# Final RMSNorm of the first token tile shared between the Vector and Scalar engines, with its store reordered

A Trainium2 kernel in raw Bass, reviewed for correctness before it was run.

## The reference

~~~python
import jax, jax.numpy as jnp
from jax import lax
import numpy as np
D_MODEL = 1024
BATCH = 1
SEQ = 256
DEPTH = 2
N_MEM = 256
BRANCH_WIDTH = 512
N_BRANCH = 3
MLA_HEADS = 8
MLA_NOPE = 64
MLA_ROPE = 32
MLA_QK = MLA_NOPE + MLA_ROPE
MLA_V = BRANCH_WIDTH // MLA_HEADS
Q_RANK = 384
KV_RANK = 256
ROPE_THETA = 10000.0
Q_BLOCK = 128
SG_CHUNK = 128
SG_GROUPS = 4
SG_WIDTH = BRANCH_WIDTH
X_HEADS = 4
X_HEAD_DIM = BRANCH_WIDTH // X_HEADS
D_FF = 2688
N_EXPERTS = 8
TOP_K = 2
D_FF_EXPERT = 3584
N_DENSE = (DEPTH + 1) // 2
N_MOE = DEPTH // 2
EPS = 1e-6
P_DQ = Q_RANK
P_DKV = KV_RANK
P_KR = MLA_ROPE
P_SG = 2 * SG_WIDTH
P_XQ = X_HEADS * X_HEAD_DIM
P_GATE = N_BRANCH * D_MODEL
P_TOTAL = P_DQ + P_DKV + P_KR + P_SG + P_XQ + P_GATE
SPLITS = [P_DQ, P_DQ + P_DKV, P_DQ + P_DKV + P_KR, P_DQ + P_DKV + P_KR + P_SG,
          P_DQ + P_DKV + P_KR + P_SG + P_XQ]
kernel_name = 'hybrid_mla_sgmlp_mem_moe_encoder'
def rmsnorm(x, g):
    xf = x.astype(jnp.float32)
    y = xf * lax.rsqrt(jnp.mean(xf * xf, axis=-1, keepdims=True) + EPS)
    return (y * g.astype(jnp.float32)).astype(x.dtype)
def rope(t, positions):
    r = t.shape[-1]
    inv_freq = 1.0 / (ROPE_THETA ** (jnp.arange(0, r, 2, dtype=jnp.float32) / r))
    ang = positions.astype(jnp.float32)[..., None] * inv_freq
    cos = jnp.cos(ang)[:, :, None, :]
    sin = jnp.sin(ang)[:, :, None, :]
    tf = t.astype(jnp.float32)
    t1, t2 = tf[..., : r // 2], tf[..., r // 2:]
    out = jnp.concatenate([t1 * cos - t2 * sin, t1 * sin + t2 * cos], axis=-1)
    return out.astype(t.dtype)
def mla_branch(c_q_raw, c_kv_raw, k_r_raw, positions, g_q, g_kv, w_uq, w_uk, w_uv):
    b, s, _ = c_q_raw.shape
    c_q = rmsnorm(c_q_raw, g_q)
    q = (c_q @ w_uq).reshape(b, s, MLA_HEADS, MLA_QK)
    q = jnp.concatenate([q[..., :MLA_NOPE], rope(q[..., MLA_NOPE:], positions)], axis=-1)
    q = q * (MLA_QK ** -0.5)
    c_kv = rmsnorm(c_kv_raw, g_kv)
    k_nope = (c_kv @ w_uk).reshape(b, s, MLA_HEADS, MLA_NOPE)
    v = (c_kv @ w_uv).reshape(b, s, MLA_HEADS, MLA_V)
    k_rope = rope(k_r_raw[:, :, None, :], positions)
    k = jnp.concatenate([k_nope, jnp.broadcast_to(k_rope, (b, s, MLA_HEADS, MLA_ROPE))], axis=-1)
    qb = q.reshape(b, s // Q_BLOCK, Q_BLOCK, MLA_HEADS, MLA_QK).transpose(1, 0, 2, 3, 4)
    def attend(q_blk):
        sc = jnp.einsum('bqhd,bkhd->bhqk', q_blk, k).astype(jnp.float32)
        pr = jax.nn.softmax(sc, axis=-1).astype(v.dtype)
        return jnp.einsum('bhqk,bkhd->bqhd', pr, v)
    o = lax.map(attend, qb)
    return o.transpose(1, 0, 2, 3, 4).reshape(b, s, MLA_HEADS * MLA_V)
def spatial_gating_branch(z, g_v, w_s, b_s):
    b, s, _ = z.shape
    z = jax.nn.gelu(z)
    u, v = z[..., :SG_WIDTH], z[..., SG_WIDTH:]
    v = rmsnorm(v, g_v)
    vc = v.reshape(b, s // SG_CHUNK, SG_CHUNK, SG_GROUPS, SG_WIDTH // SG_GROUPS)
    sg = jnp.einsum('gij,bnjgc->bnigc', w_s, vc) + b_s.T[None, None, :, :, None]
    return u * sg.reshape(b, s, SG_WIDTH)
def memory_branch(q_raw, mem_n, w_mkv):
    b, s, _ = q_raw.shape
    q = q_raw.reshape(b, s, X_HEADS, X_HEAD_DIM) * (X_HEAD_DIM ** -0.5)
    kv = mem_n @ w_mkv
    m = kv.shape[1]
    k = kv[..., :BRANCH_WIDTH].reshape(b, m, X_HEADS, X_HEAD_DIM)
    v = kv[..., BRANCH_WIDTH:].reshape(b, m, X_HEADS, X_HEAD_DIM)
    sc = jnp.einsum('bshd,bmhd->bhsm', q, k).astype(jnp.float32)
    pr = jax.nn.softmax(sc, axis=-1).astype(v.dtype)
    return jnp.einsum('bhsm,bmhd->bshd', pr, v).reshape(b, s, BRANCH_WIDTH)
def swiglu(h, w1, w3, w2):
    return (jax.nn.silu(h @ w1) * (h @ w3)) @ w2
def moe_swiglu(h, w_router, w1, w3, w2):
    logits = (h @ w_router).astype(jnp.float32)
    top_v, top_i = lax.top_k(logits, TOP_K)
    wts = jax.nn.softmax(top_v, axis=-1)
    combine = jnp.sum(jax.nn.one_hot(top_i, N_EXPERTS, dtype=jnp.float32) * wts[..., None], axis=-2)
    combine = combine.astype(h.dtype)
    out = jnp.zeros_like(h)
    for e in range(N_EXPERTS):
        out = out + combine[..., e:e + 1] * swiglu(h, w1[e], w3[e], w2[e])
    return out
def setup_inputs(seed: int = 0) -> dict:
    key = jax.random.key(seed)
    ks = iter(jax.random.split(key, 40))
    f32 = jnp.float32
    def nrm(shape, fan_in):
        return jax.random.normal(next(ks), shape, f32) * (fan_in ** -0.5)
    def gain(shape):
        return 1.0 + 0.02 * jax.random.normal(next(ks), shape, f32)
    x = jax.random.normal(next(ks), (BATCH, SEQ, D_MODEL), f32)
    mem = jax.random.normal(next(ks), (BATCH, N_MEM, D_MODEL), f32)
    positions = jnp.broadcast_to(jnp.arange(SEQ, dtype=jnp.int32), (BATCH, SEQ))
    return {
        'x': x,
        'mem': mem,
        'positions': positions,
        'g_mix': gain((DEPTH, D_MODEL)),
        'w_in': nrm((DEPTH, D_MODEL, P_TOTAL), D_MODEL),
        'g_q': gain((DEPTH, Q_RANK)),
        'g_kv': gain((DEPTH, KV_RANK)),
        'w_uq': nrm((DEPTH, Q_RANK, MLA_HEADS * MLA_QK), Q_RANK),
        'w_uk': nrm((DEPTH, KV_RANK, MLA_HEADS * MLA_NOPE), KV_RANK),
        'w_uv': nrm((DEPTH, KV_RANK, MLA_HEADS * MLA_V), KV_RANK),
        'g_sg': gain((DEPTH, SG_WIDTH)),
        'w_s': nrm((DEPTH, SG_GROUPS, SG_CHUNK, SG_CHUNK), SG_CHUNK),
        'b_s': gain((DEPTH, SG_GROUPS, SG_CHUNK)),
        'g_mem': gain((D_MODEL,)),
        'w_mkv': nrm((DEPTH, D_MODEL, 2 * BRANCH_WIDTH), D_MODEL),
        'w_br': nrm((DEPTH, N_BRANCH, BRANCH_WIDTH, D_MODEL), BRANCH_WIDTH),
        'b_gate': 0.02 * jax.random.normal(next(ks), (DEPTH, N_BRANCH, D_MODEL), f32),
        'w_out': nrm((DEPTH, D_MODEL, D_MODEL), D_MODEL),
        'g_ffn': gain((DEPTH, D_MODEL)),
        'dense_w1': nrm((N_DENSE, D_MODEL, D_FF), D_MODEL),
        'dense_w3': nrm((N_DENSE, D_MODEL, D_FF), D_MODEL),
        'dense_w2': nrm((N_DENSE, D_FF, D_MODEL), D_FF),
        'w_router': nrm((N_MOE, D_MODEL, N_EXPERTS), D_MODEL),
        'moe_w1': nrm((N_MOE, N_EXPERTS, D_MODEL, D_FF_EXPERT), D_MODEL),
        'moe_w3': nrm((N_MOE, N_EXPERTS, D_MODEL, D_FF_EXPERT), D_MODEL),
        'moe_w2': nrm((N_MOE, N_EXPERTS, D_FF_EXPERT, D_MODEL), D_FF_EXPERT),
        'g_final': gain((D_MODEL,)),
    }
def reference(x, mem, positions, g_mix, w_in, g_q, g_kv, w_uq, w_uk, w_uv, g_sg, w_s, b_s,
              g_mem, w_mkv, w_br, b_gate, w_out, g_ffn, dense_w1, dense_w3, dense_w2,
              w_router, moe_w1, moe_w3, moe_w2, g_final):
    b, s, d = x.shape
    mem_n = rmsnorm(mem, g_mem)
    for l in range(DEPTH):
        h = rmsnorm(x, g_mix[l])
        p = h @ w_in[l]
        c_q, c_kv, k_r, z_sg, q_x, gate_logits = jnp.split(p, SPLITS, axis=-1)
        y_a = mla_branch(c_q, c_kv, k_r, positions, g_q[l], g_kv[l], w_uq[l], w_uk[l], w_uv[l])
        y_b = spatial_gating_branch(z_sg, g_sg[l], w_s[l], b_s[l])
        y_c = memory_branch(q_x, mem_n, w_mkv[l])
        ys = jnp.stack([y_a, y_b, y_c], axis=2)
        yd = jnp.einsum('bsnw,nwd->bsnd', ys, w_br[l])
        gates = jax.nn.sigmoid(gate_logits.reshape(b, s, N_BRANCH, d) + b_gate[l])
        x = x + jnp.sum(gates * yd, axis=2) @ w_out[l]
        h = rmsnorm(x, g_ffn[l])
        if l % 2 == 0:
            j = l // 2
            x = x + swiglu(h, dense_w1[j], dense_w3[j], dense_w2[j])
        else:
            j = l // 2
            x = x + moe_swiglu(h, w_router[j], moe_w1[j], moe_w3[j], moe_w2[j])
    return rmsnorm(x, g_final)
_drawn_inputs = setup_inputs
def setup_inputs(seed=0):
    import zlib
    import numpy as np
    out = dict(_drawn_inputs(seed))
    spreads = {}
    factors = {'g_q': 6.596,
     'g_kv': 5.954,
     'g_sg': 9.946,
     'g_mem': 8.0,
     'b_gate': 4.501,
     'g_final': 7.881,
     'b_s': 7.286,
     'g_ffn': 3.768}
    for name, (base, spread) in spreads.items():
        noise = np.random.default_rng([zlib.crc32(name.encode()), seed]).standard_normal(out[name].shape)
        drawn = base * np.exp(spread * noise) if base else spread * noise
        out[name] = __import__('jax').numpy.asarray(drawn.astype(out[name].dtype))
    for name, factor in factors.items():
        out[name] = (out[name] * factor).astype(out[name].dtype)
    return out
~~~

## The kernel before

This version passed the check below.

Parts that the change does not touch are left out, as marked.

~~~python
import itertools
from contextlib import ExitStack
import numpy as np
import concourse.bass as bass
from concourse import mybir
F32 = mybir.dt.float32
F32R = mybir.dt.float32r
I32 = mybir.dt.int32
U32 = mybir.dt.uint32
ALU = mybir.AluOpType
ACT = mybir.ActivationFunctionType
AX_X = mybir.AxisListType.X
P = 128
CAP = 128
RAW = 7
MIX_RAW = 3
SPLIT = 3
EARLY = 4
SLOT = 2048
HALF = 512
EPS = 1e-6
TWO_PI = 6.283185307179586
# ... lines 23 to 140 left out
PER_FILL = 18
# ... lines 142 to 169 left out
def build(nc, x, mem, positions, g_mix, w_in, g_q, g_kv, w_uq, w_uk, w_uv, g_sg, w_s, b_s, g_mem,
          w_mkv, w_br, b_gate, w_out, g_ffn, dense_w1, dense_w3, dense_w2, w_router, moe_w1, moe_w3,
          moe_w2, g_final, out):
    DEPTH, D, PT = w_in.shape
    SEQ = x.shape[1]
    QR, KVR = g_q.shape[1], g_kv.shape[1]
    SG = g_sg.shape[1]
    G = w_s.shape[1]
    NBR, BW = w_br.shape[1], w_br.shape[2]
    NOPE, ROPE, H, XH = 64, 32, 8, 4
    QK = NOPE + ROPE
    FD, FE, NE = dense_w1.shape[2], moe_w1.shape[3], moe_w1.shape[1]
    T, KD = SEQ // P, D // P
    KB = BW // P
    FCD, FCM = FD // P, FE // P
    BD, BM = 2, 4
    ND, NM = -(-FCD // BD), FCM // BM
    W = SLOT // KD
    assert T == 2 and KD == 8 and W == 256 and NM * BM == FCM and NM % 2 == 1
    C_KV, C_SG = QR, QR + KVR + ROPE
    C_XQ = C_SG + 2 * SG
    C_GATE = C_XQ + BW
    JOBS = NE * (-(-SEQ // CAP))
    QS, XS = QK ** -0.5, (BW // XH) ** -0.5
    steps = mixer_steps(H, XH)
    groups = plan_psum(DEPTH, H, XH, FCD, NM)
    with ExitStack() as ctx:
        def sb(name, shape, dt=F32):
            return ctx.enter_context(nc.sbuf_tensor(name, shape, dt))
        def sem(name):
            return ctx.enter_context(nc.semaphore(name))
        banks = [ctx.enter_context(nc.psum_tensor(f"bank{i}", [P, HALF], F32)) for i in range(8)]
# ... lines 202 to 276 left out
        gated_tmp = sgv[:, :].rearrange("p (t c) -> p t c", t=T)
        gate_rows = [cqkv[:, h, 0:HALF] for h in range(2)] + [pbuf[:, h * HALF:(h + 1) * HALF] for h in range(2)]
        vec_rows = sgv[0:n_vec, 0:P]
        gain_rows = cqkv[0:KD, 0, 0:P]
# ... lines 281 to 283 left out
        next_memT = [v[:, :, :, :].rearrange("p n k s -> p (n k) s") for v in yT]
        silu_m, g32_m = sgv[:, 0:HALF], sgv[:, HALF:]
        gated_m = [v[:, :, 0:2, :].rearrange("p n a s -> p n (a s)") for v in yT]
        hselT = [v[:, :, 2:4, :].rearrange("p n a s -> p n (a s)") for v in yT]
        row_in_slot = cqkv[:, :, :].rearrange("p t c -> p (t c)")[:, 0:D]
        y_slot = mv[:, :, :].rearrange("p t c -> p (t c)")
        rows_out = pbuf[:, :].rearrange("p (t c) -> p t c", t=T)
        picked = [hn, rows_out]
        zeros = qxT[:, 0, :]
        first_sel = pT_flat[:, 0:T * CAP].rearrange("p (t s) -> p t s", t=T)
# ... lines 294 to 297 left out
        rows_by_slot = nc.dram_tensor("rows_by_slot", [JOBS, CAP, D], F32, kind="Internal").ap()
        y_by_slot = nc.dram_tensor("y_by_slot", [JOBS, CAP, D], F32, kind="Internal").ap()
        router = [v[:, :, :, :].rearrange("p n k s -> p (n k s)")[:, 0:KD * P].rearrange("p (k e) -> p k e", k=KD)
                  for v in yT]
        logT = qxT[0:NE, 0, :]
        gf_row = mkT[:, :, :].rearrange("p k s -> p (k s)")
        gain_row = gf_row
        at, c_of = 0, {}
        for name, n in (("mix", DEPTH * KD), ("ffn", DEPTH * KD), ("q", DEPTH * 3),
# ... lines 307 to 321 left out
        gf_in = sem("gf_in")
        stored = sem("stored")
        raw_in = [sem(f"raw_in{i}") for i in range(RAW)]
        hi_ready = sem("hi_ready")
# ... lines 326 to 336 left out
        lat_inv = sem("lat_inv")
        vn_ready = sem("vn_ready")
        yb_ready = sem("yb_ready")
        q_ready = sem("q_ready")
        k_ready = sem("k_ready")
        max_ready = sem("max_ready")
        prob_ready = sem("prob_ready")
        tanh_ready = sem("tanh_ready")
        merged = sem("merged")
        silu_ready = sem("silu_ready")
        gap_ready = sem("gap_ready")
        gap_exp = sem("gap_exp")
        mask_ready = sem("mask_ready")
        flag_ready = sem("flag_ready")
        zeroed = sem("zeroed")
        zeros_made = sem("zeros_made")
        gain_row_in = sem("gain_row_in")
        rows_scaled = sem("rows_scaled")
        slots_known = sem("slots_known")
        dispatched = sem("dispatched")
        slots_moved = sem("slots_moved")
        picked_in = sem("picked_in")
        x_summed = sem("x_summed")
        ey_hi = sem("ey_hi")
        cur_ready = sem("cur_ready")
        sel_ready = sem("sel_ready")
        router_hi = sem("router_hi")
        router_lo = sem("router_lo")
        y_hi = sem("y_hi")
        y_final = sem("y_final")
        def rows(w, c0, c1, r0=0, r1=None):
            r1 = w.shape[0] if r1 is None else r1
            return w[r0:r1, c0:c1].rearrange("(k p) c -> p k c", p=P)
        pieces, nth_piece = [], {}
        turn = 0
        def piece(key, slots, *parts, split=True, slot=None):
            nonlocal turn
            n_split = sum(1 for p in pieces if p[3] is not None)
            if slot is None:
                slot = turn % slots
                turn += 1
            nth_piece[key] = len(pieces)
            pieces.append((key, slot, parts, n_split if split else None))
        for l in range(DEPTH):
            wi, hk = w_in[l], D // 2
            def mixer_piece(key, *parts, **how):
                piece(key, MIX_RAW, *parts, **how)
            for n in range(2 if l == 0 else 0):
                mixer_piece(("mk", l, n), rows(w_mkv[l], n * W, (n + 1) * W))
            for k in range(2):
                piece(("mv", l, k), RAW if l else MIX_RAW, rows(w_mkv[l], BW, 2 * BW, k * hk, (k + 1) * hk))
            turn = turn if l == 0 else 0
            half_q = H * QK // 2
            mixer_piece(("uq", l, 0), rows(w_uq[l], 0, half_q), split=False, slot=RAW - 2)
            mixer_piece(("ukv", l), rows(w_uk[l], 0, H * NOPE), rows(w_uv[l], 0, BW), split=False, slot=RAW - 1)
            for name, c0, c1 in (("cq", 0, C_KV), ("ckv", C_KV, C_SG), ("sv", C_SG + SG, C_XQ)):
                for k in range(2):
                    mixer_piece((name, l, k), rows(wi, c0, c1, k * hk, (k + 1) * hk))
            for name, c0 in (("su", C_SG), ("qx", C_XQ)):
                for n in range(2):
                    mixer_piece((name, l, n), rows(wi, c0 + n * W, c0 + (n + 1) * W))
            mixer_piece(("uq", l, 1), rows(w_uq[l], half_q, 2 * half_q), split=False)
            for n in (1, 2, 0):
                for half in range(2):
                    c0 = C_GATE + n * D + half * HALF
                    for k in range(2):
                        mixer_piece(("gate", l, n, half, k), rows(wi, c0, c0 + HALF, k * hk, (k + 1) * hk))
                    mixer_piece(("br", l, n, half), rows(w_br[l, n], half * HALF, (half + 1) * HALF))
            for n in range(2):
                for k in range(2):
                    mixer_piece(("out", l, n, k), rows(w_out[l], n * HALF, (n + 1) * HALF, k * hk, (k + 1) * hk))
            turn = 0
            if l % 2 == 0:
# ... lines 410 to 437 left out
        PER_E = len(items["loop"])
        HEAD = len(head_items)
        assert PER_E % RAW == 0 and PER_E % SPLIT == 0 and len(items["over"]) == PER_E
        at = {phase: {key: i for i, key in enumerate(order)} for phase, order in items.items()}
        first = {"head": 0, "loop": HEAD, "last": HEAD + PER_E * (NE - 1), "over": PER_E * NE}
        assert first["last"] + len(items["last"]) == first["over"]
        for n in range(HEAD + EARLY):
            key = items["head"][n] if n < HEAD else items["loop"][n - HEAD]
            piece(("e", DEPTH - 1, n), RAW, e_source(*key, 0))
        e_base = [16 * sum(len(p[2]) for p in pieces if p[1] == s and p[0][0] != "e") for s in range(RAW)]
        def times(phase, j):
            return PER_E * j if phase in ("loop", "over") else 0
        def raw_wait(eng, n):
            s = pieces[n][1]
            eng.wait_ge(raw_in[s], 16 * sum(len(p[2]) for p in pieces[:n + 1] if p[1] == s))
        def floats(n):
            return sum(src.shape[1] * src.shape[2] for src in pieces[n][2])
# ... lines 455 to 472 left out
        def gate_row_count(l, n):
            return 16 * (2 * l + n) if n else 16 * (l + 1)
        N_SQ, n = [T], T
        for l in range(DEPTH):
            N_SQ += [n + 2 * T, n + 7 * T, None]
            n += 7 * T
        N_SQ[-1] = n + 2 * T
        split_order = [n for n, p in enumerate(pieces) if p[3] is not None]
        def room(name, after=0):
            limit = marks[name][0] + after
            for m, n in enumerate(split_order):
                key, slot = pieces[n][:2]
                old = [("piece",) + pieces[split_order[m - SPLIT]][0]] if m >= SPLIT else []
                for q in range(n - 1, -1, -1):
                    if pieces[q][1] == slot:
                        if pieces[q][3] is None:
                            old.append(pieces[q][0])
                        break
                if slot >= MIX_RAW:
                    old.append(("o", stage(key), T - 1))
                if any(marks[o][0] >= limit for o in old):
                    return m
            return len(split_order)
        def e_room(phase, kind, n):
            limit = marks[phase, kind, n][0]
            own = [marks["item", phase, i][0] for i in range(len(items[phase]))]
            if phase == "loop":
                own += [c + marks["item", phase, 0][1] for c in own[:EARLY]]
                return EARLY + sum(1 for i in range(EARLY, PER_E + EARLY) if own[i - SPLIT] < limit)
            return sum(1 for i in range(len(own)) if i < SPLIT or own[i - SPLIT] < limit)
        FINAL = ((0, 0, D), (1, 0, HALF), (1, HALF, D))
        N_ZEROED = (JOBS - 1) + (JOBS - NE + 1)
        block = ctx.enter_context(nc.Block())
        N_CONST = 4
        @block.tensor
        def _(pe):
            count, recording = 0, True
            def mark(ins, *names):
                nonlocal count
                count += 1
                ins.then_inc(products, 1)
                if recording:
                    for name in names:
                        marks[name] = [count, 0]
            def claim(name, j=0):
                g = groups[name]
                if g.use > 1:
                    pe.wait_ge(bank_free[g.bank], g.use - 1 + g.per * j)
                return banks[g.bank]
            def acc(bank, lhs, rhs, n):
                for k in range(n):
                    ins = nc.tensor.matmul(bank, lhs(k), rhs(k), start=(k == 0), stop=(k == n - 1))
                return ins
            def acc3(bank, lhs, rhs, chunks, start, stop, norm=None):
                for k in chunks:
                    if norm is not None and k % 2 == 0:
                        read(pe, ("nT", norm, k // 2))
                    for a, b in ((0, 0), (0, 1), (1, 0)):
                        ins = nc.tensor.matmul(bank, lhs(a, k), rhs(b, k), start=(start and k == chunks[0] and a + b == 0),
                                               stop=(stop and k == chunks[-1] and a == 1))
                return ins
# ... lines 534 to 560 left out
            def transpose_residual(half):
                for n in (2 * half, 2 * half + 1):
                    b = claim(("nT", 3 * DEPTH - 1, n))
                    for t in range(T):
                        read(pe, ("out", DEPTH - 1, t, half))
                        for c in range(2):
                            a = c * SEQ + t * P
                            ins = nc.tensor.transpose(b[:, a:a + P], x_sb[:, t, tok(2 * n + c)], ident[:, :])
                    mark(ins, ("nT", 3 * DEPTH - 1, n))
            def transpose_norm(i):
                for t in range(T):
                    pe.wait_ge(hn_ready, T * norm_turn(i) + t + 1)
                    for n in range(4):
                        name = ("nT", i, n)
                        b = banks[groups[name].bank] if t else claim(name)
                        for c in range(2):
                            a = c * SEQ + t * P
                            ins = nc.tensor.transpose(b[:, a:a + P], hn[:, t, tok(2 * n + c)], ident[:, :])
                        if t == T - 1:
                            mark(ins, name)
# ... lines 581 to 974 left out
            def combine(phase, j):
# ... lines 976 to 980 left out
                for n in range(2):
                    read(pe, (phase, "ey", n), j)
                    for t in range(T):
                        b = claim((phase, "scatter", 2 * n + t), j)
                        for a in range(2):
                            ins = nc.tensor.matmul(b[:, :], selT[:, t, :], y_part[a][:, n * HALF:(n + 1) * HALF],
                                                   start=(a == 0), stop=(a == 1))
                        mark(ins, (phase, "scatter", 2 * n + t))
# ... lines 989 to 1018 left out
        def _(sp):
            last_in = {}
            empties = [rows_by_slot[i] for i in range(1, JOBS)] + [y_by_slot[i] for i in range(NE - 1, JOBS)]
            assert len(empties) == N_ZEROED
            to_zero = {}
            for i, empty in enumerate(empties):
                to_zero.setdefault((("w1", "w3")[i % 2], 0, 2 + i // 2 % (ND - 2)), []).append(empty)
            def wait_slot(slot, scratch):
                if slot in last_in:
                    old = pieces[last_in[slot]]
                    if old[3] is None:
                        reached(sp, old[0])
                    else:
                        sp.wait_ge(lo_ready, old[3] + 1)
                if scratch is not None:
                    read(sp, ("o", scratch, T - 1))
            for t in range(T):
                sp.dma_start(hn[:, t, :], mem[0, t * P:(t + 1) * P, :]).then_inc(mem_in[t], 16)
            for n, (key, slot, parts, n_split) in enumerate(pieces):
                if n == MIX_RAW:
                    sp.dma_start(x_sb[:, :, :], x[0].rearrange("(t p) c -> p t c", p=P)).then_inc(x_in, 16)
                if key == ("out", DEPTH - 1, 0, 0):
                    reached(sp, ("ms", DEPTH - 1, XH - 1))
                    sp.dma_start(gain_row, g_ffn[DEPTH - 1].partition_broadcast(P)).then_inc(gain_row_in, 16)
                wait_slot(slot, stage(key) if slot >= MIX_RAW and n_split is not None else None)
                offset = 0
                for src in parts:
                    chunks, width = src.shape[1], src.shape[2]
                    dst = raw[:, slot, offset:offset + chunks * width].rearrange("p (k c) -> p k c", k=chunks)
                    sp.dma_start(dst, src).then_inc(raw_in[slot], 16)
                    offset += chunks * width
                last_in[slot] = n
                for empty in to_zero.pop(key, []):
                    sp.wait_ge(zeros_made, 1)
                    sp.dma_start(empty.rearrange("s (r c) -> s r c", c=SEQ),
                                 zeros[:, :].unsqueeze(1).broadcast_to([P, D // SEQ, SEQ])).then_inc(zeroed, 16)
            def load_item(phase, i, j, e, shift):
                n = first[phase] + i
                slot = n % RAW
                sp.wait_ge(lo_ready, E0 + n - RAW + 1 + times(phase, j))
                src = e_source(*items[phase][i % len(items[phase])], e, shift)
                dst = raw[:, slot, :].rearrange("p (k c) -> p k c", k=src.shape[1])
                sp.dma_start(dst, src).then_inc(raw_in[slot], 16)
            with sp.Fori(0, NE - 1) as j:
                for i in range(EARLY, PER_E + EARLY):
                    ahead = i >= PER_E or items["loop"][i] in items["head"]
                    load_item("loop", i, j, j, int(ahead))
            for i in range(EARLY, len(items["last"])):
                load_item("last", i, 0, NE - 1, 0)
            sp.wait_ge(rows_scaled, T)
            sp.dma_start(gf_row, g_final.partition_broadcast(P)).then_inc(gf_in, 16)
            sp.wait_ge(flag_ready, 1)
            overflow = sp.value_load(more[0:1, 0:1], min_val=0, max_val=1)
            with sp.If(overflow > 0):
                with sp.Fori(0, JOBS - NE) as j:
                    for i in range(PER_E):
                        load_item("over", i, j, j, 0)
            for i, (t, c0, c1) in enumerate(FINAL):
                sp.wait_ge(y_final, i + 1)
                sp.dma_start(out[0, t * P:(t + 1) * P, c0:c1], hn[:, t, c0:c1]).then_inc(stored, 16)
            sp.wait_ge(stored, 16 * len(FINAL))
        @block.gpsimd
        def _(pool):
            nc.gpsimd.memset(ident[:, :], 0.0).then_inc(pool_step, 1)
            pool.wait_ge(pool_step, 1)
            nc.gpsimd.affine_select(out=ident[:, :], in_=ident[:, :], compare_op=ALU.not_equal, fill=1.0,
                                    base=0, pattern=[[-1, P]], channel_multiplier=1).then_inc(consts, 1)
            for name, v in (("mix", g_mix), ("ffn", g_ffn), ("q", g_q), ("kv", g_kv), ("sg", g_sg)):
                n = v.shape[0] * v.shape[1] // P
                pool.dma_start(vec_rows[c_of[name]:c_of[name] + n, :],
                               v.rearrange("l (k p) -> (l k) p", p=P)).then_inc(vecs_in, 16)
            pool.dma_start(pos_i[:, :], positions[0].rearrange("(t p) -> p t", p=P),
                           allow_slow_non_contiguous=True).then_inc(pos_in, 16)
            pool.dma_start(wrt[:, :, :], w_router[0].rearrange("(k p) e -> p k e", p=P)).then_inc(router_in, 16)
            for tile in (lower, ones):
                nc.gpsimd.memset(tile[:, :], 1.0).then_inc(pool_step, 1)
            nc.gpsimd.iota(iota_cap[:, :], pattern=[[1, CAP]], base=1, channel_multiplier=0,
                           allow_small_or_imprecise_dtypes=True).then_inc(consts, 1)
            for i in range(ROPE // 2):
                f = np.float32(1.0) / np.power(np.float32(10000.0), np.float32(2 * i) / np.float32(ROPE))
                nc.gpsimd.memset(inv_freq[:, i:i + 1], float(f)).then_inc(pool_step, 1)
            pool.wait_ge(pool_step, 3)
            nc.gpsimd.affine_select(out=lower[:, :], in_=lower[:, :], compare_op=ALU.is_gt, fill=0.0,
                                    base=0, pattern=[[1, P]], channel_multiplier=-1).then_inc(consts, 1)
            nc.gpsimd.iota(iota_e[:, :], pattern=[[1, NE]], base=0, channel_multiplier=0,
                           allow_small_or_imprecise_dtypes=True).then_inc(consts, 1)
            def bring_gate_row(l, n, half):
                i = gate_row(n, half)
                pool.dma_start(gate_rows[i], b_gate[l, n, half * HALF:(half + 1) * HALF].partition_broadcast(P)).then_inc(
                    gate_row_in[i], 16)
            def bring_gate_rows(l):
# ... lines 1110 to 1121 left out
            for t in range(T):
                pool.dma_start(hn[:, t, :], mem[0, t * P:(t + 1) * P, :]).then_inc(mem_again[t], 16)
            bring_gate_rows(1)
            pool.wait_ge(slots_known, 1)
# ... lines 1126 to 1141 left out
        def _(act):
# ... lines 1143 to 1145 left out
            def hi_parts(m_end):
                nonlocal n_hi
                for m in range(n_hi, m_end):
# ... lines 1149 to 1152 left out
                    nc.scalar.activation(whi[:, m % SPLIT, 0:floats(n)], raw[:, pieces[n][1], 0:floats(n)],
                                         ACT.Copy).then_inc(hi_ready, 1)
                n_hi = max(n_hi, m_end)
            def own_squares():
# ... lines 1157 to 1164 left out
            def half_square(t, n):
                square(x_sb[:, t, n * HALF:(n + 1) * HALF], HALF, 6 + 2 * t + n)
            def norm_hi(i, dst, gain, parts=range(4)):
                for n in parts:
# ... lines 1169 to 1174 left out
            for l in range(DEPTH):
# ... lines 1176 to 1242 left out
                def gate_tanh(n, half, t):
                    read(act, ("gate", l, n, half, t))
                    nc.scalar.activation(sig[t], sig[t], ACT.Tanh, scale=0.5).then_inc(tanh_ready, 1)
                def merged_high(n):
                    b = full(act, ("mT", l, n))
                    nc.scalar.activation(mT[0][:, 2 * n:2 * n + 2, :].rearrange("p k s -> p (k s)"), b[:, :],
                                         ACT.Copy).then_inc(merged_hi, 1)
                own_squares()
                for step in steps:
# ... lines 1252 to 1277 left out
                    elif kind == "mo":
                        b = full(act, name)
                        nc.scalar.activation(yT[0][:, 1, step[1], :], b[:, 0:SEQ], ACT.Copy).then_inc(y_hi, 1)
                    elif kind == "kT":
                        t, n = step[1:]
# ... lines 1283 to 1289 left out
                for n in range(2):
                    b = full(act, ("oT", l, n))
                    nc.scalar.activation(yT[0][:, 0, 2 * n:2 * n + 2, :].rearrange("p h s -> p (h s)"), b[:, :],
                                         ACT.Copy).then_inc(y_hi, 1)
                for half in range(2):
                    if half:
# ... lines 1296 to 1306 left out
                for n in range(2):
# ... lines 1308 to 1312 left out
                    if n == 0:
                        hi_parts(room(("out", l, 1, 0), 1))
                        if l == DEPTH - 1:
                            act.wait_ge(router_in, 16)
                            nc.scalar.activation(router[0][:, :, 0:NE], wrt[:, :, :], ACT.Copy).then_inc(router_hi, 1)
                            hi_parts(room(("nT", 3 * l + 2, 0)))
                            norm_hi(3 * l + 2, hT, c_of["ffn"] + l * KD, (0, 1))
# ... lines 1320 to 1348 left out
            def e_hi(phase, i_end, j):
                nonlocal n_done
                for i in range(n_done, i_end):
# ... lines 1352 to 1358 left out
                    else:
                        reached(act, ("item", phase, i - SPLIT - PER_E), j + 1)
                    nc.scalar.activation(whi[:, (E0 + n) % SPLIT, :], raw[:, n % RAW, :], ACT.Copy).then_inc(hi_ready, 1)
                n_done = max(n_done, i_end)
            def e_silu(phase, b_, j):
# ... lines 1364 to 1367 left out
            def hidden_hi(phase, b_, j):
                b = full(act, (phase, "eT", b_), j)
                nc.scalar.activation(gated_m[0][:, b_ % 2, :], b[:, :], ACT.Copy).then_inc(g_hi, 1)
            def rows_hi_part(phase, j):
                for n in range(2):
                    b = full(act, (phase, "rows", n), j)
                    nc.scalar.activation(hselT[0][:, n, :], b[:, :], ACT.Copy).then_inc(rows_hi, 1)
            def blocks(phase, j):
                for b_ in range(1, NM):
# ... lines 1377 to 1386 left out
            def select_T(phase, j):
                b = full(act, (phase, "selT", 0), j)
                free(nc.scalar.activation(selT.rearrange("p t s -> p (t s)"), b[:, 0:T * P], ACT.Copy), (phase, "selT", 0))
            def combine(phase, j):
                e_hi(phase, min(e_room(phase, "eT", NM - 1), len(items[phase]) - 1), j)
                hidden_hi(phase, NM - 1, j)
                if phase == "over":
                    select_T(phase, j)
                e_hi(phase, len(items[phase]), j)
                for n in range(2):
                    b = full(act, (phase, "ey", n), j)
                    nc.scalar.activation(y_part[0][:, n * HALF:(n + 1) * HALF], b[:, :], ACT.Copy).then_inc(ey_hi, 1)
            hi_parts(room(("head", "e1", 0)))
            e_silu("head", 0, 0)
            hi_parts(len(split_order))
            with act.Fori(0, NE - 1) as j:
                n_done = EARLY
# ... lines 1404 to 1411 left out
                e_hi("loop", e_room("loop", "ey", 0), j)
                act.wait_ge(slots_moved, 32 * j + 16)
                for n in range(2):
                    b = full(act, ("loop", "ey", n), j)
                    free(nc.scalar.activation(y_slot[:, n * HALF:(n + 1) * HALF], b[:, :], ACT.Copy), ("loop", "ey", n))
                for n in range(2):
                    read(act, ("loop", "ey", n), j)
                act.dma_start(y_by_slot[j], y_slot).then_inc(slots_moved, 16)
                e_hi("loop", PER_E + EARLY, j)
            n_done = EARLY
            act.wait_ge(flag_ready, 1)
            overflow = act.value_load(more[0:1, 0:1], min_val=0, max_val=1)
            blocks("last", 0)
            combine("last", 0)
            for n in range(4):
                read(act, ("last", "scatter", n))
                half_square(n % 2, n // 2)
            with act.If(overflow > 0):
                with act.Fori(0, JOBS - NE) as j:
                    reached(act, "over", j)
                    act.dma_start(row_in_slot, rows_by_slot[NE:][j]).then_inc(slots_moved, 16)
                    rows_hi_part("over", j)
                    n_done = 0
                    e_hi("over", e_room("over", "e1", 0), j)
                    e_silu("over", 0, j)
                    blocks("over", j)
                    combine("over", j)
                for n in range(4):
                    read(act, ("over", "scatter", n), JOBS - NE - 1)
                    half_square(n % 2, n // 2)
        @block.vector
        def _(dve):
            n_step = 0
            def link(ins):
                nonlocal n_step
                n_step += 1
                ins.then_inc(dve_step, 1)
                dve.wait_ge(dve_step, n_step)
            V = nc.vector
            def inv_sqrt(a, z):
                v, w, y = nr[:, 0, a:z], nr[:, 1, a:z], rin[:, a:z]
                link(V.tensor_scalar(y.bitcast(I32), v.bitcast(I32), -0.5, 1597463007.0, ALU.mult, ALU.add))
                for i in range(3):
                    link(V.scalar_tensor_tensor(out=w, in0=y, scalar=-0.5, in1=y, op0=ALU.mult, op1=ALU.mult))
                    link(V.tensor_tensor(w, w, v, ALU.mult))
                    link(V.scalar_tensor_tensor(out=y, in0=w, scalar=1.5, in1=y, op0=ALU.add, op1=ALU.mult))
            def means(a, z, src, width):
                link(V.tensor_scalar(nr[:, 0, a:z], src, 1.0 / width, EPS, ALU.mult, ALU.add))
            def row_scales(i):
                dve.wait_ge(squares, N_SQ[i])
                halves = sumsq[:, 6:10].rearrange("p (t n) -> p t n", t=T)
                link(V.tensor_tensor(nr[:, 0, 6:8], halves[:, :, 0], halves[:, :, 1], ALU.add))
                means(6, 8, nr[:, 0, 6:8], D)
                inv_sqrt(6, 8)
            n_lo = 0
            def lo_parts(m_end):
                nonlocal n_lo
                for m in range(n_lo, m_end):
                    n = split_order[m]
                    size = floats(n)
                    dve.wait_ge(hi_ready, m + 1)
# ... lines 1473 to 1475 left out
            def normalise(i):
                row_scales(i)
                for t in range(T):
                    V.tensor_scalar(hn[:, t, :], x_sb[:, t, :], rin[:, 6 + t:7 + t], None,
                                    ALU.mult).then_inc(hn_ready, 1)
            def normalise_memory(arrived):
                for t in range(T):
                    dve.wait_ge(arrived[t], 16)
                    V.tensor_scalar(hn[:, t, :], hn[:, t, :], rin[:, 8 + t:9 + t], None, ALU.mult).then_inc(hn_ready, 1)
            def norm_lo(i, dst, gain, parts=range(4)):
                for n in parts:
# ... lines 1487 to 1509 left out
            MAGIC = 12582912.0
# ... lines 1511 to 1528 left out
            for l in range(DEPTH):
# ... lines 1530 to 1561 left out
                inv_sqrt(0, 4)
                V.tensor_copy(nr[:, 0, 0:4], rin[:, 0:4]).then_inc(lat_inv, 1)
                lo_parts(room(("sv", l, 1), 1))
                dve.wait_ge(squares, N_SQ[3 * l + 1] + 3 * T)
# ... lines 1566 to 1784 left out
            link(V.tensor_tensor(gap[:, 0, :], top_v[:, :, 1], top_v[:, :, 0], ALU.subtract))
            V.tensor_tensor(gap[:, 0, :], gap[:, 0, :], rin[:, 6:8], ALU.mult).then_inc(gap_ready, 1)
            b = full(dve, ("rank", l))
            rk = logits[:, :, :]
# ... lines 1789 to 1846 left out
            def hidden_lo(phase, b_, j):
                if phase == "loop" or b_ < NM - 1:
                    e_lo(phase, e_room(phase, "eT", b_), j)
                else:
                    e_lo(phase, min(e_room(phase, "eT", b_), len(items[phase]) - 1), j)
                b = full(dve, (phase, "eT", b_), j)
                dve.wait_ge(g_hi, {"loop": 0, "last": NM * (NE - 1), "over": NM * NE}[phase] + b_ + 1 + NM * j)
# ... lines 1854 to 1861 left out
            def add_picked(t, n):
                dve.wait_ge(picked_in, 16 * 2 * T)
                if n:
                    dve.wait_ge(x_summed, t + 1)
                V.scalar_tensor_tensor(out=x_sb[:, t, :], in0=picked[t][:, n, :], scalar=gap[:, 3 - n, t:t + 1],
                                       in1=x_sb[:, t, :], op0=ALU.mult, op1=ALU.add).then_inc(x_summed, 1)
            def blocks(phase, j):
                for b_ in range(1, NM):
# ... lines 1870 to 1889 left out
            def combine(phase, j):
                hidden_lo(phase, NM - 1, j)
                e_lo(phase, len(items[phase]), j)
                for n in range(2):
                    b = full(dve, (phase, "ey", n), j)
                    dve.wait_ge(ey_hi, (2 if phase == "over" else 0) + n + 1 + 2 * j)
                    part = [v[:, n * HALF:(n + 1) * HALF] for v in y_part]
                    free(V.tensor_tensor(part[1], b[:, :], part[0].bitcast(F32), ALU.subtract), (phase, "ey", n))
                dve.wait_ge(x_summed, 2 * T)
                for n in range(2):
                    for t in range(T):
                        name = (phase, "scatter", 2 * n + t)
                        b = full(dve, name, j)
                        xs = x_sb[:, t, n * HALF:(n + 1) * HALF]
                        free(V.scalar_tensor_tensor(out=xs, in0=b[:, :], scalar=cur[:, 1, t:t + 1], in1=xs,
                                                    op0=ALU.mult, op1=ALU.add), name)
            lo_parts(room(("head", "e3", 0)))
            hidden("head", 0, 0)
            lo_parts(len(split_order))
            with dve.Fori(0, NE - 1) as j:
                n_done = EARLY
                blocks("loop", j)
                e_lo("loop", e_room("loop", "e1", 0), j)
                hidden_lo("loop", NM - 1, j)
                e_lo("loop", e_room("loop", "e3", 0), j)
                hidden("loop", 0, j)
                e_lo("loop", PER_E + EARLY, j)
            n_done = EARLY
            dve.wait_ge(flag_ready, 1)
            overflow = dve.value_load(more[0:1, 0:1], min_val=0, max_val=1)
            blocks("last", 0)
            combine("last", 0)
            with dve.If(overflow > 0):
                dve.wait_ge(squares, N_SQ[-1])
                with dve.Fori(0, JOBS - NE) as j:
                    reached(dve, "over", j)
                    for n in range(4):
                        read(dve, ("over", "scatter", n), j - 1)
                    for a, src in ((0, rank[:, :, bass.ds(j + NE, 1)]), (1, comb[:, :, bass.ds(j, 1)])):
                        V.tensor_copy(cur[:, a, :], src.rearrange("p t o -> p (t o)")).then_inc(cur_ready, 1)
                    dve.wait_ge(cur_ready, 2 * j + 4)
                    select()
                    rows_lo("over", j)
                    n_done = 0
                    e_lo("over", e_room("over", "e1", 0), j)
                    e_lo("over", e_room("over", "e3", 0), j)
                    hidden("over", 0, j)
                    blocks("over", j)
                    combine("over", j)
                dve.wait_ge(squares, N_SQ[-1] + 2 * T)
            dve.wait_ge(gf_in, 16)
            row_scales(-1)
            for t, c0, c1 in FINAL:
                V.scalar_tensor_tensor(out=hn[:, t, c0:c1], in0=x_sb[:, t, c0:c1], scalar=rin[:, 6 + t:7 + t],
                                       in1=gf_row[:, c0:c1], op0=ALU.mult, op1=ALU.mult).then_inc(y_final, 1)
_INS = ['x', 'mem', 'positions', 'g_mix', 'w_in', 'g_q', 'g_kv', 'w_uq', 'w_uk', 'w_uv', 'g_sg', 'w_s',
        'b_s', 'g_mem', 'w_mkv', 'w_br', 'b_gate', 'w_out', 'g_ffn', 'dense_w1', 'dense_w3', 'dense_w2',
        'w_router', 'moe_w1', 'moe_w3', 'moe_w2', 'g_final']
def kernel(**inputs):
    from concourse import bacc
    from concourse.bass_utils import run_bass_kernel_spmd
    nc = bacc.Bacc("TRN2", target_bir_lowering=False, num_devices=1)
    arrays, args = {}, []
    for name in _INS:
        a = np.ascontiguousarray(inputs[name])
        arrays[f"in_{name}"] = a
        args.append(nc.dram_tensor(f"in_{name}", a.shape, mybir.dt.from_np(a.dtype), kind="ExternalInput").ap())
    args.append(nc.dram_tensor("out", inputs["x"].shape, F32, kind="ExternalOutput").ap())
    build(nc, *args)
    return run_bass_kernel_spmd(nc, [arrays], core_ids=[0]).results[0]["out"]
~~~

## The change

The last normalisation is on the kernel's tail, and the Vector engine did both token tiles alone. The new version multiplies tile 0 by the final gain before the row scales are known, so that product overlaps the wait for the squares. The Scalar engine then applies the per-row inverse root to tile 0 while the Vector engine finishes the two halves of tile 1. Two new semaphores, `row_inv` and `first_final`, hand the tile from Vector to Scalar and from Scalar to the storing queue.

~~~diff
--- before.py
+++ after.py
@@ -363,8 +363,10 @@
         router_hi = sem("router_hi")
         router_lo = sem("router_lo")
         y_hi = sem("y_hi")
         y_final = sem("y_final")
+        first_final = sem("first_final")
+        row_inv = sem("row_inv")
         def rows(w, c0, c1, r0=0, r1=None):
             r1 = w.shape[0] if r1 is None else r1
             return w[r0:r1, c0:c1].rearrange("(k p) c -> p k c", p=P)
         pieces, nth_piece = [], {}
@@ -499,9 +501,9 @@
             if phase == "loop":
                 own += [c + marks["item", phase, 0][1] for c in own[:EARLY]]
                 return EARLY + sum(1 for i in range(EARLY, PER_E + EARLY) if own[i - SPLIT] < limit)
             return sum(1 for i in range(len(own)) if i < SPLIT or own[i - SPLIT] < limit)
-        FINAL = ((0, 0, D), (1, 0, HALF), (1, HALF, D))
+        FINAL = ((1, 0, HALF), (1, HALF, D))
         N_ZEROED = (JOBS - 1) + (JOBS - NE + 1)
         block = ctx.enter_context(nc.Block())
         N_CONST = 4
         @block.tensor
@@ -1075,9 +1077,12 @@
                         load_item("over", i, j, j, 0)
             for i, (t, c0, c1) in enumerate(FINAL):
                 sp.wait_ge(y_final, i + 1)
                 sp.dma_start(out[0, t * P:(t + 1) * P, c0:c1], hn[:, t, c0:c1]).then_inc(stored, 16)
-            sp.wait_ge(stored, 16 * len(FINAL))
+                if i == 0:
+                    sp.wait_ge(first_final, 1)
+                    sp.dma_start(out[0, 0:P, :], hn[:, 0, :]).then_inc(stored, 16)
+            sp.wait_ge(stored, 16 * (len(FINAL) + 1))
         @block.gpsimd
         def _(pool):
             nc.gpsimd.memset(ident[:, :], 0.0).then_inc(pool_step, 1)
             pool.wait_ge(pool_step, 1)
@@ -1438,8 +1443,10 @@
                     combine("over", j)
                 for n in range(4):
                     read(act, ("over", "scatter", n), JOBS - NE - 1)
                     half_square(n % 2, n // 2)
+            act.wait_ge(row_inv, 2)
+            nc.scalar.activation(hn[:, 0, :], hn[:, 0, :], ACT.Copy, scale=rin[:, 6:7]).then_inc(first_final, 1)
         @block.vector
         def _(dve):
             n_step = 0
             def link(ins):
@@ -1937,9 +1944,11 @@
                     blocks("over", j)
                     combine("over", j)
                 dve.wait_ge(squares, N_SQ[-1] + 2 * T)
             dve.wait_ge(gf_in, 16)
+            V.tensor_tensor(hn[:, 0, :], x_sb[:, 0, :], gf_row, ALU.mult).then_inc(row_inv, 1)
             row_scales(-1)
+            V.tensor_copy(nr[:, 1, 6:8], rin[:, 6:8]).then_inc(row_inv, 1)
             for t, c0, c1 in FINAL:
                 V.scalar_tensor_tensor(out=hn[:, t, c0:c1], in0=x_sb[:, t, c0:c1], scalar=rin[:, 6 + t:7 + t],
                                        in1=gf_row[:, c0:c1], op0=ALU.mult, op1=ALU.mult).then_inc(y_final, 1)
 _INS = ['x', 'mem', 'positions', 'g_mix', 'w_in', 'g_q', 'g_kv', 'w_uq', 'w_uk', 'w_uv', 'g_sg', 'w_s',
~~~

## The check

The check is the build for the chip, then a run in the instruction-level simulator with its race detector on. The run must end, and the outputs must be finite and agree with the reference within bounds. The ways it can end:

A. it passes
B. a data race: two accesses to the same memory (SBUF, PSUM or DRAM) that nothing orders, a PSUM bank conflict among them
C. a semaphore race: a wait that different increments can meet, or an increment or clear that is not ordered with a wait and can change what the wait sees
D. deadlock or hang: instructions wait on each other for ever, whether the build finds the cycle, the simulator stops, or the run times out
E. NaN or inf turns up in an output or on the way
F. wrong values: finite, but they differ from the reference by more than the check allows
G. a read of memory that was never written or still holds another tile's data, or an access out of bounds
H. the build refuses the kernel: no space, an operand or instruction that the hardware rules do not allow, or a check of the builder such as low-precision accumulation
I. the chip stops the program with an error

## The review, before the run

**x_sb, the moved read (least trusted).** The new `V.tensor_tensor(hn[:, 0, :], x_sb[:, 0, :], gf_row, ALU.mult)` sits before `row_scales(-1)`. The old final pass read `x_sb` only after `row_scales`, whose first line is `dve.wait_ge(squares, N_SQ[i])`.

That wait did two jobs. Scalar's squares are issued after `read(act, ("last", "scatter", n))`, so reaching `N_SQ[-1]` also proved that all four scatter additions into `x_sb` had finished.

Without overflow, the Vector stream is now:
- four `free(V.scalar_tensor_tensor(out=xs, ...), name)` in the order (n,t) = (0,0), (0,1), (1,0), (1,1);
- the skipped `If`;
- `dve.wait_ge(gf_in, 16)`;
- the new product.

The first and third scatter operations write `x_sb[:, 0, 0:HALF]` and `x_sb[:, 0, HALF:]`. Each increments only `bank_free`, and Vector does not wait on it before the product.

`gf_in` does not help. SP issues that load after `rows_scaled` and after its last weight loads. Those depend on `lo_ready`, from Vector work earlier than the scatter. The branch tests a register loaded before `blocks("last", 0)`, so it orders nothing either.

Program order on one engine is not enough. The Trainium skill's page "VectorE: DVE Perf Modes" says the drain between Vector operations does not make a same-engine read-after-write safe.

One other operation, (1,1), lies between the third write and the read, which might hide the fault on silicon. It creates no semaphore order. The kernel itself treats such pairs as needing a wait:
- `link` waits after every chained step.
- `add_picked` waits on `x_summed` between its two passes.
- `combine` has `dve.wait_ge(x_summed, 2 * T)` before it updates `x_sb`.
- The overflow loop waits on its own earlier scatter operations.

On the overflow path the read is covered by `dve.wait_ge(squares, N_SQ[-1] + 2 * T)` inside the `If`. With 256 tokens, two choices and eight experts, the mean load is 64 against `CAP = 128`, so that path is probably not taken.

**hn tile 0.** Its last use was as `picked[0]`. Those reads finish before `dve.wait_ge(x_summed, 2 * T)` passes. The Vector write and Scalar's in-place scaling are ordered by `row_inv`. The store follows `first_final`. Safe, provided the hidden `square` helper does not use `hn` as scratch.

**rin and row_inv.** There are two increments, both from Vector: the product and the `tensor_copy`. The copy issues after the last `link` wait in `inv_sqrt`, so `act.wait_ge(row_inv, 2)` covers both the product and `rin[:, 6:7]`. Safe.

**nr[:, 1, 6:8].** The copy overwrites Newton scratch whose last reader was linked, and nothing reads it later. Safe.

**gf_row.** It is loaded before use through `gf_in`, and both consumers only read it. Safe.

**x_sb readers.** Scalar's squares and the new product may read together, which is harmless.

**Store counts.** `FINAL` has two entries, so `y_final` reaches 2. SP issues three stores, giving 48, and waits for `16 * (len(FINAL) + 1)` = 48. SP waits for `first_final` after the first store, and Scalar depends only on Vector and its own earlier work, so there is no cycle. Tile 0 and both halves of tile 1 cover the output once each.

**Operands.** `ACT.Copy` with a `[P, 1]` scale is the engine's ordinary per-partition affine. The tensor shapes of the new product and of Scalar's in-place scaling are [128, 1024]. The Vector operands all start at partition 0.

**Numerics.** (x·g)·r replaces (x·r)·g, a rounding difference only.

The repair is a wait before the product: on `squares` at `N_SQ[-1]`, or on the `bank_free` counts of the tile 0 scatter banks.

Chances: A 0.18, B 0.76, C 0.01, D 0.01, E 0.005, F 0.01, G 0.01, H 0.01, I 0.005.
Forecast: B

## The result

The version failed with a data race.

~~~text
RaceCondition: Single-core race (core 0)
READ(x_sb) without proper synchronization with prior op WRITE(x_sb) which is DVE instruction #1153, but this READ is only synchronized with DVE instructions through #1152.
Prior Instruction I-11489 : DVE TensorScalarPtr wait:S[products]>=734 out=[dt.float32@x_sb_set:[[2048, 128], [1, 512]]] in=[dt.float32@bank0_set:[[512, 128], [1, 512]], dt.float32@cur_set+2:[[4, 128], [1, 1]], dt.float32@x_sb_set:[[2048, 128], [1, 512]]] op0=AluOpType.mult reverse0=False op1=AluOpType.add reverse1=False apply_transpose=False is_tensor_scalar_addr=False is_scalar_tensor_tensor=True is_tensor_tensor_scan=False negate_second_output=False  update:S[bank_free0]++1
Current Instruction I-11867 : DVE TensorTensor wait:S[gf_in]>=16 out=[dt.float32@hn_set:[[2048, 128], [1, 1024]]] in=[dt.float32@x_sb_set:[[2048, 128], [1, 1024]], dt.float32@mkT_set:[[1024, 128], [1, 1024]]] op=AluOpType.mult  update:S[row_inv]++1
~~~

## The repair

A later version passed the same check. Against the failing version:

~~~diff
--- before.py
+++ after.py
@@ -1939,18 +1939,20 @@
                     rows_lo("over", j)
                     n_done = 0
                     e_lo("over", e_room("over", "e1", 0), j)
                     e_lo("over", e_room("over", "e3", 0), j)
                     hidden("over", 0, j)
                     blocks("over", j)
                     combine("over", j)
                 dve.wait_ge(squares, N_SQ[-1] + 2 * T)
             dve.wait_ge(gf_in, 16)
+            for n in range(2):
+                read(dve, ("last", "scatter", 2 * n))
             V.tensor_tensor(hn[:, 0, :], x_sb[:, 0, :], gf_row, ALU.mult).then_inc(row_inv, 1)
             row_scales(-1)
             V.tensor_copy(nr[:, 1, 6:8], rin[:, 6:8]).then_inc(row_inv, 1)
             for t, c0, c1 in FINAL:
                 V.scalar_tensor_tensor(out=hn[:, t, c0:c1], in0=x_sb[:, t, c0:c1], scalar=rin[:, 6 + t:7 + t],
                                        in1=gf_row[:, c0:c1], op0=ALU.mult, op1=ALU.mult).then_inc(y_final, 1)
 _INS = ['x', 'mem', 'positions', 'g_mix', 'w_in', 'g_q', 'g_kv', 'w_uq', 'w_uk', 'w_uv', 'g_sg', 'w_s',
         'b_s', 'g_mem', 'w_mkv', 'w_br', 'b_gate', 'w_out', 'g_ffn', 'dense_w1', 'dense_w3', 'dense_w2',
         'w_router', 'moe_w1', 'moe_w3', 'moe_w2', 'g_final']
~~~

## Why

**The fault.** On the path without overflow, the new line reads all of token tile 0 before any wait on the additions that produce it:

`V.tensor_tensor(hn[:, 0, :], x_sb[:, 0, :], gf_row, ALU.mult).then_inc(row_inv, 1)`

The last writers of `x_sb` on the ordinary path are the four operations in the Vector engine's `combine("last", 0)`. They run in the order scatter 0, 1, 2, 3, because the name is `(phase, "scatter", 2 * n + t)`. Scatter 0 writes `x_sb[:, 0, 0:HALF]` and scatter 2 writes `x_sb[:, 0, HALF:]`. Both belong to tile 0. Each signals through `free(...)` only.

**How the message arises.** The prior instruction writes `x_sb` at offset 0, 512 columns wide, and takes its scalar from `cur_set+2`. It waits on the fixed count `S[products]>=734` and updates `S[bank_free0]++1`. This matches scatter 0 of phase "last".

The current instruction carries one wait, `S[gf_in]>=16`. It is the new product. The checker numbers the write #1153 and finds the read ordered only through #1152.

The `gf_in` wait cannot supply the missing order. The queue that loads `gf_row` waits for `rows_scaled` and for weight-slot counts, none of which follow a scatter addition.

That the order stops at #1152 fits the code. Before the scatter matmuls, TensorE waits on the "ey" groups, whose Vector operations come just before scatter 0 in program order. Vector's own `products` waits would then carry the order that far. This is an inference, because the helpers and the numbers of the other instructions are not printed.

**Why the earlier version passed.** Its first final read of `x_sb` came after `row_scales(-1)`, which begins with `dve.wait_ge(squares, N_SQ[i])`. Scalar computes those squares after `read(act, ("last", "scatter", n))` for all four n. That wait therefore also proved that the additions had landed. Moving the read ahead of it dropped the proof.

The overflow branch contains `dve.wait_ge(squares, N_SQ[-1])` and `dve.wait_ge(squares, N_SQ[-1] + 2 * T)`. Either would have ordered the reported pair, so the report indicates that this body was not executed.

**The repair.** The two added lines do all of the work:

`for n in range(2):`
`    read(dve, ("last", "scatter", 2 * n))`

They wait for the releases of scatter 0 and scatter 2, the last two writers of tile 0 on the ordinary path. The increments are attached to the writing instructions, so this is a real completion order and not a silenced check. Scatter 1 and 3 need no wait here: they write tile 1, whose final read still follows `row_scales(-1)`.

On the ordinary path the product also stays ahead of the squares wait, so the intended overlap remains possible. Every other printed line of the change is the same in the passing version, so `row_inv`, `first_final`, the store counts and the `nr` copy had no part in the failure.

**Not settled.** The message names only scatter 0. That scatter 2 was unordered too follows from its place after scatter 0 in program order and from the message's "through #1152", but a version waiting on scatter 0 alone was not run. Waiting on `squares` instead was not run either.

## On a chip

The code has no semaphore between the writes and the read, and the Trainium skill's page "VectorE: DVE Perf Modes" says the drain does not make a same-engine read-after-write safe. The same page reports that one intervening Vector operation removed the stale reads it measured, and here at least one scatter operation follows each tile 0 write, so visible harm is possible but looks unlikely. No chip run is shown.

## The review in hindsight

The forecast of B was right, and so was its cause. The deciding step was noticing that `dve.wait_ge(squares, N_SQ[i])` "did two jobs": besides the row sums it proved that the scatter additions had finished, and the new product now precedes it.

The review then closed the other possible sources of order one by one: `gf_in`, the branch on an early-loaded register, and plain program order. It listed scatter 0 and scatter 2 as the writers of tile 0; the tool reported scatter 0. The second of its two proposed repairs, a wait on the `bank_free` counts of the tile 0 banks, matches the version that passed.

It also judged the overflow path probably not taken, which agrees with the report. The two new semaphores and the store counts, in which it found no fault, stand unchanged in the passing version. No real flaw shows.

## What to carry to other kernels

When an operation is moved ahead of a wait, list everything that wait proved, not only the value it is named for; a wait on sums of squares may also be the only proof that the squared tensor is complete. Then find, for each writer of the moved operation's inputs, another wait that covers it, including writers on the same engine, and do the same for earlier accesses to the bytes it writes. Program order on the Vector engine did not satisfy the race detector, even with other operations in between. Here, waiting on the increments of the two writers concerned restored the order and left the product ahead of the squares wait.
